# A change to a kernel

A Trainium2 kernel in Tile. Each change is traced through the code before it is run; then its result is given, and at the end why.

## The inputs

From the reference program:

~~~python
D_MODEL = 1024
BATCH = 1
SEQ = 512
DEPTH = 1
CHUNK = 64
D_MIX = D_MODEL
HEAD_DIM = 64
ATT_WIDTH = 3 * D_MIX // 8
ATT_HEADS = ATT_WIDTH // HEAD_DIM
ATT_PAST_CHUNKS = 8
ATT_BAND = (ATT_PAST_CHUNKS + 1) * CHUNK
REL_CLIP = 128
ML_WIDTH = 3 * D_MIX // 8
ML_HEADS = ML_WIDTH // HEAD_DIM
CONV_WIDTH = 4
GLA_WIDTH = D_MIX - ATT_WIDTH - ML_WIDTH
GLA_HEADS = 4
GLA_DV = GLA_WIDTH // GLA_HEADS
GLA_DK = GLA_DV // 2
GLA_KW = GLA_HEADS * GLA_DK
GLA_RANK = 16
GLA_TAU = 16.0
IN_SPLITS = (ATT_WIDTH, ATT_WIDTH, ATT_WIDTH, ATT_WIDTH,
             ML_WIDTH, ML_WIDTH, ML_WIDTH, ML_WIDTH, ML_HEADS, ML_HEADS, ML_WIDTH,
             GLA_KW, GLA_KW, GLA_WIDTH, GLA_RANK, GLA_WIDTH)
D_IN = sum(IN_SPLITS)
EPS = 1e-6
NEG = -1e30
MLA_HEADS = 8
QK_NOPE_DIM = 64
QK_ROPE_DIM = 32
QK_HEAD_DIM = QK_NOPE_DIM + QK_ROPE_DIM
V_HEAD_DIM = 64
Q_LORA_RANK = 256
KV_LORA_RANK = 128
ROPE_THETA = 10000.0
Q_BLOCK = 128
MLA_OUT = MLA_HEADS * V_HEAD_DIM
RWKV_HEADS = 8
def setup_inputs(seed=0):
    out = dict(first_inputs(seed))
    for name, value in second_inputs(seed + 1).items():
        if name != "x":
            out[name + "_2"] = value
    return out
def setup_inputs(seed=0):
    import zlib
    import numpy as np
    out = dict(_drawn_inputs(seed))
    spreads = {}
    factors = {'b_alpha': 2.772,
     'rel_bias': 7.004,
     'q_norm_g_2': 3.966,
     'kv_norm_g_2': 3.301,
     'mla_out_g_2': 4.472,
     'rwkv_w2_2': 8.0,
     'rwkv_a0_2': 4.002,
     'rwkv_a2_2': 4.034,
     'rwkv_k_k_2': 8.0,
     'rwkv_k_a_2': 5.991,
     'rwkv_gn_g_2': 6.605,
     'rwkv_gn_b_2': 7.302,
     'router_b_2': 3.964,
     'exp_b1_2': 8.0,
     'exp_b2_2': 6.427,
     'ln2_g_2': 2.809,
     'ln2_b_2': 2.863}
    for name, (base, spread) in spreads.items():
        noise = np.random.default_rng([zlib.crc32(name.encode()), seed]).standard_normal(out[name].shape)
        drawn = base * np.exp(spread * noise) if base else spread * noise
        out[name] = __import__('jax').numpy.asarray(drawn.astype(out[name].dtype))
    for name, factor in factors.items():
        out[name] = (out[name] * factor).astype(out[name].dtype)
    return out
~~~

## The kernel

This version passes the check below. Parts that the changes do not touch are left out, as marked.

~~~python
import numpy as np
from contextlib import ExitStack
from types import SimpleNamespace
import concourse.bass as bass
from concourse import mybir
F32 = mybir.dt.float32
F32R = mybir.dt.float32r
I32 = mybir.dt.int32
U32 = mybir.dt.uint32
U8 = mybir.dt.uint8
AF = mybir.ActivationFunctionType
OP = mybir.AluOpType
AX = mybir.AxisListType
PSUM = bass.MemoryType.PSUM
P = 128
S = 512
NT = S // P
NI = 2 * NT
D = 1024
KD = D // P
EPS = 1e-6
LN_EPS = 1e-5
GN_EPS = 64e-5
NEG = -1e30
E = 32
# ... lines 26 to 34 stand in the diff
PV = {}
_o = 0
for _n, _w in (("norm_g", 8), ("conv", 24), ("b_alpha", 1), ("bi", 1), ("bf", 1),
               ("mu", 14), ("w0", 4), ("a0", 4), ("k_k", 4), ("k_a", 4), ("r_k", 4), ("emb_g", 8), ("emb_b", 8),
               ("q_g", 2), ("kv_g", 1), ("c", 8), ("ab0", 8), ("ab1", 8), ("ab3", 8), ("ab4", 8), ("ln1_g", 8), ("ln1_b", 8)):
# ... lines 40 to 42 left out
RV = {}
_o = 0
for _n, _w in (("ml_g", 384), ("gla_g", 256), ("final_g", 1024), ("emb_g", 1024), ("emb_b", 1024),
               ("mla_g", 512), ("gn_g", 512), ("gn_b", 512), ("ln1_g", 1024), ("ln1_b", 1024), ("ln2_g", 1024),
               ("ln2_b", 1024), ("router_b", 32), ("ada_b", 6144)):
    RV[_n] = slice(_o, _o + _w)
    _o += _w
RV_N = _o
def constants():
# ... lines 52 to 58 left out
    gm.append(((t // LEVELS[-1] == u // LEVELS[-1]) & (t <= u)).astype(np.float32))
# ... lines 60 to 70 left out
    for n, sz in enumerate((16, 32)):
# ... lines 72 to 75 left out
    c["eye16"] = np.broadcast_to(np.eye(16, dtype=np.float32).reshape(1, 256), (P, 256)).copy()
# ... lines 77 to 85 left out
    c["places"] = np.broadcast_to(np.stack([np.array(PLACES), 32 * np.array(BLOCKS), np.where(e == 0, 2.0 ** 20, 0) - e]),
                                  (P, 3, E)).astype(np.float32)
    c["group"] = (i[:, None] // 32).astype(np.float32)
    c["invf"] = np.broadcast_to((10000.0 ** (-np.arange(0, 32, 2, dtype=np.float64) / 32)).astype(np.float32), (P, 16)).copy()
    return c
class K:
    def __init__(self, tc, nc, I, ctx):
        self.tc, self.nc, self.I, self.ctx = tc, nc, I, ctx
        self.uid = 0
    def pool(self, name, bufs=1, space=None, ctx=None, side=None):
        kw = {} if space is None else {"space": space}
        if side is not None:
            kw["side"] = side
        if space is not bass.MemoryType.DRAM:
            kw["reuse_waits"] = "tile"
        return (ctx or self.ctx).enter_context(self.tc.tile_pool(name=name, bufs=bufs, **kw))
    def t(self, pool, shape, dt=F32, tag=None, bufs=None):
        self.uid += 1
        kw = {}
        if tag is not None:
            kw["tag"] = tag
        if bufs is not None:
            kw["bufs"] = bufs
        return pool.tile(list(shape), dt, name=f"{tag or 't'}_{self.uid}", **kw)
    def unit(self, src, nk, n, parts=None, after=(), gain=None):
# ... lines 111 to 115 left out
        if gain is not None:
            nc.gpsimd.tensor_mul(r, r, gain)
        if parts is None:
# ... lines 119 to 121 left out
        with ExitStack() as order:
            for ins in after:
                order.enter_context(self.tc.issue_after(ins))
            nc.scalar.copy(hi, r)
            nc.vector.tensor_sub(lo, r, hi)
        return hi, lo
    def mm3(self, out, ah, al, bh, bl, first, last):
# ... lines 129 to 131 left out
        return mm(out, al, bh, start=False, stop=last)
    def rsqrt(self, out, x, n, scale, eps):
        self.nc.vector.tensor_scalar(out=out, in0=x, scalar1=scale, scalar2=eps, op0=OP.mult, op1=OP.add)
        return self.nc.gpsimd.tensor_tensor(out=out, in0=out, in1=self.mhalf[:, :n], op=OP.pow)
    def stream(self, ctx, usize, raw, hi, lo, side="right"):
# ... lines 137 to 142 left out
    nc, I = k.nc, k.I
# ... lines 144 to 157 left out
def transpose_split(k, psp, src, nk, hi, lo, scale=None, src_tag=None):
    nc = k.nc
    for kk in range(nk):
        ps = k.t(psp, [P, S], tag="ps")
        for t in range(NT):
            nc.tensor.transpose(ps[:, t * P:(t + 1) * P], src(t, kk), k.ident)
        evac_split(k, ps, hi[:, kk], lo[:, kk], None if scale is None else scale(kk))
def evac_split(k, ps, hi, lo, sc=None):
    nc = k.nc
    if sc is None:
        nc.scalar.copy(hi, ps)
        nc.vector.tensor_sub(lo, ps, hi)
    else:
        nc.scalar.activation(hi, ps, AF.Identity, scale=sc)
        nc.vector.scalar_tensor_tensor(out=lo, in0=ps, scalar=sc, in1=hi.bitcast(F32), op0=OP.mult, op1=OP.subtract)
def block1(k):
    nc, I, tc = k.nc, k.I, k.tc
    st = ExitStack()
    with st:
# ... lines 177 to 182 left out
        y = k.t(yp, [P, NT, D], tag="y")
        w = I["w_in"].rearrange("(k p) n -> p k n", p=P)
        body = ExitStack()
        with body:
# ... lines 187 to 189 left out
            with k.tc.tile_pool(name="x1", bufs=1) as xp:
                junk = k.t(xp, [P, D], tag="junk")
                x = k.t(xp, [P, NT, D], tag="x")
# ... lines 193 to 196 left out
                for t in range(NT):
                    nc.scalar.activation(junk, x[:, t], AF.Square, accum_out=ss[:, t:t + 1])
                    k.rsqrt(rs[:, t:t + 1], ss[:, t:t + 1], 1, 1.0 / D, EPS)
# ... lines 200 to 204 left out
            mod = Mod(k, k.pool("mod", 2, None, mctx, "right"), psb)
            def proj_T(c0, n, evac):
                run_all(proj_T_pieces(c0, n, evac))
            def proj_T_pieces(c0, n, evac):
# ... lines 209 to 211 left out
                for i, (uh, ul) in enumerate(us):
# ... lines 213 to 229 left out
            def proj_tok_pieces(c0, n, evac):
# ... lines 231 to 235 left out
                for i, (uh, ul) in enumerate(us):
# ... lines 237 to 260 left out
        b2 = Block2(k)
# ... lines 262 to 265 left out
        x = k.t(op, [P, NT, D], tag="xr")
        for t in range(NT):
            nc.scalar.dma_start(x[:, t], I["x"][t * P:(t + 1) * P])
        fg = bcast(k, op, "final_g", "fg")
# ... lines 270 to 286 left out
        def finish(ps, t, nh):
            ns = slice(nh * S, (nh + 1) * S)
            xt = x[:, t, ns]
# ... lines 290 to 292 left out
            nc.vector.tensor_mul(xt, xt, fg[:, ns])
            nc.vector.bn_stats(stats[t][:, nh], xt)
            if nh:
                b2.rows(t, x[:, t], stats[t], ss[:, t], ow)
# ... lines 297 to 300 left out
        for n, i in enumerate(order):
# ... lines 302 to 311 left out
        for t in range(NT):
            for i in order:
                product(pss[t], t, i, ur[i])
                if t > 1 and i == order[0]:
                    b2.inputs(t - 2, x[:, t - 2], ow, psp)
            finish(pss[t], t, 1)
        for t in (2, 3):
            b2.inputs(t, x[:, t], ow, psp)
    return b2
def silu2(k, pool, out, ps, n, tag):
    th = k.t(pool, [P, S], tag=tag)[:, :n]
    k.nc.scalar.activation(th, ps, AF.Tanh, scale=0.5)
    k.nc.vector.scalar_tensor_tensor(out=out, in0=th, scalar=1.0, in1=ps, op0=OP.add, op1=OP.mult)
def log_sigmoid(k, pool, out, x, n, rows, bias):
# ... lines 326 to 329 left out
    nc.scalar.activation(a, x, AF.Abs, bias=bias)
    nc.scalar.activation(a, a, AF.Exp, scale=-1.0)
    nc.scalar.activation(a, a, AF.Ln, bias=k.one[rows])
    nc.vector.tensor_scalar(out=m, in0=x, scalar1=bias, scalar2=0.0, op0=OP.add, op1=OP.min)
    nc.vector.tensor_sub(out, m, a)
def gla(k, proj_T, proj_tok, psp, y, ctx, more):
    nc, I = k.nc, k.I
# ... lines 337 to 345 left out
    with k.tc.tile_pool(name="glam", bufs=1) as mp:
# ... lines 347 to 488 left out
def mlstm(k, proj_T, proj_tok, psp, psb, y, mp, mw, more, step, early):
    nc, I = k.nc, k.I
    gctx = ExitStack()
    tp = k.pool("mlt", 1, None, gctx)
    gate = k.t(mp, [P, NT, 38], tag="gate")
    nc.gpsimd.memset(gate, 0.0)
    A = y[:, :, 384:768]
# ... lines 496 to 530 left out
    uT = k.t(mp, [P, NT, 38], tag="uT")
# ... lines 532 to 589 left out
    norm = head_norm(k, mw, num[:, :, :, 0:64], rden.rearrange("p t h -> p (t h)"), A, A, 6, gg)
# ... lines 591 to 597 left out
def attention_inputs(k, a, proj_T_pieces, proj_tok_pieces, ap):
    nc, I = k.nc, k.I
    qk = a.qk = k.t(ap, [P, 6, S], tag="qk")
    v = a.v = k.t(ap, [P, NT, 384], tag="v")
    bias = a.bias = k.t(ap, [P, 6, S], tag="bias")
# ... lines 603 to 617 left out
def attention(k, a, psp, y, aw, step):
    nc = k.nc
    qk, v, bias = a.qk, a.v, a.bias
# ... lines 621 to 638 left out
        st = SimpleNamespace()
# ... lines 640 to 652 left out
    ps = k.t(psp, [P, S], tag="ps")
# ... lines 654 to 697 left out
def bcast(k, pool, name, tag, n=None, off=0, bufs=None, eng=None):
    sl = RV[name]
    n = n or sl.stop - sl.start
    t = k.t(pool, [P, n], tag=tag, bufs=bufs)
    (eng or k.nc.scalar).dma_start(t, k.I["rv"][0:1, sl.start + off:sl.start + off + n].to_broadcast([P, n]))
    return t
# ... lines 704 to 712 left out
    nc, I = k.nc, k.I
# ... lines 714 to 736 left out
        nc.scalar.activation(k.cosn, n, AF.Sin, scale=-1.0, bias=half)
# ... lines 738 to 741 left out
        ps = k.t(psp, [P, S], tag="ps")
# ... lines 743 to 745 left out
class Mod:
# ... lines 747 to 751 left out
        nc.scalar.activation(self.act, c, AF.Tanh, scale=0.5)
# ... lines 753 to 764 left out
        v, kk = divmod(n, KD)
        self.raw.append(k.t(self.pool, [P, D], tag="mraw"))
# ... lines 767 to 780 left out
    def piece(self, v, kk):
# ... lines 782 to 792 left out
        ps = k.t(self.psp, [P, S], tag="ps")
# ... lines 794 to 799 left out
        if v == 5:
            sc, sh = k.modc[:, 2], k.modc[:, 3]
            nc.vector.scalar_tensor_tensor(out=sc, in0=self.cols[:, 2], scalar=1.0, in1=k.pv[:, PV["ab4"]], op0=OP.add, op1=OP.add)
            nc.vector.tensor_mul(sh, sc, k.pv[:, PV["ln1_b"]])
            nc.vector.tensor_mul(sc, sc, k.pv[:, PV["ln1_g"]])
# ... lines 805 to 808 left out
            rows = k.t(self.pool, [P, D], tag="mraw")[:32, :P]
            nc.vector.tensor_copy(rows, ps[:32, :P])
            nc.sync.dma_start(k.modd.rearrange("v (k p) -> (v k) p", p=P), rows)
MR = {n: i for i, n in enumerate(("gt1", "sh2", "sc2", "gt2", "ln1_g", "ln1_b", "emb_g", "emb_b"))}
def mod_rows(k, pool):
# ... lines 814 to 817 left out
    row = lambda sl: k.I["rv"][0, sl].rearrange("(p c) -> p c", p=P)
# ... lines 819 to 825 left out
    sc, sh, g, t = m[:, MR["sc2"]], m[:, MR["sh2"]], m[:, MR["ln1_g"]], b[:, 0]
    nc.vector.tensor_mul(t, m[:, MR["ln1_b"]], sc)
# ... lines 828 to 831 left out
def mod_row(k, pool, name, tag, lo=0, n=D, bufs=None, eng=None):
    t = k.t(pool, [P, n], tag=tag, bufs=bufs)
    v = MR[name]
    (eng or k.nc.scalar).dma_start(t, k.modr[v:v + 1, lo:lo + n].to_broadcast([P, n]))
    return t
def layer_stats(k, pool, x, eps):
    nc = k.nc
    st = k.t(pool, [P, 2, 6], tag="ln_st")
    for j in range(2):
        nc.vector.bn_stats(st[:, j], x[:, j * S:(j + 1) * S])
    mv = k.t(pool, [P, 2], tag="ln_mv")
# ... lines 843 to 849 left out
class Block2:
# ... lines 851 to 860 left out
    def rows(self, t, x, stats, ss, pool):
        k = self.k
        nc = k.nc
        mv = k.t(pool, [P, 2], tag="mv")
# ... lines 865 to 871 left out
        nc.scalar.activation(x, x, AF.Identity, scale=mv[:, 1:2], bias=e[:, 1:2])
        nc.sync.dma_start(self.xd[t * P:(t + 1) * P], x)
    def inputs(self, t, x, pool, psp):
        k = self.k
        nc = k.nc
        if t == 0:
            sc = self.sc = k.t(pool, [P, KD], tag="sc", bufs=1)
            sh = self.sh = k.t(pool, [P, KD], tag="sh", bufs=1)
            nc.vector.scalar_tensor_tensor(out=sc, in0=k.modc[:, 1], scalar=1.0, in1=k.pv[:, PV["emb_g"]], op0=OP.add, op1=OP.mult)
            nc.vector.scalar_tensor_tensor(out=sh, in0=k.modc[:, 1], scalar=1.0, in1=k.pv[:, PV["emb_b"]], op0=OP.add, op1=OP.mult)
            nc.vector.tensor_add(sh, sh, k.modc[:, 0])
        ts = slice(t * P, (t + 1) * P)
        for i in range(2):
            ks = slice(i * 4, i * 4 + 4)
            ps = k.t(psp, [P, S], tag="ps")
            for j in range(4):
                nc.tensor.transpose(ps[:, j * P:(j + 1) * P], x[:, (i * 4 + j) * P:(i * 4 + j + 1) * P], k.ident)
            p3 = ps.rearrange("p (a n) -> p a n", a=4)
            h = k.t(pool, [P, 4, P], tag="hT")
            if i:
                for j in range(4):
                    kk = i * 4 + j
                    nc.scalar.activation(h[:, j], p3[:, j], AF.Identity, scale=self.sc[:, kk:kk + 1], bias=self.sh[:, kk:kk + 1])
            else:
                b3 = lambda a: a[:, ks].unsqueeze(2).to_broadcast([P, 4, P])
                nc.vector.tensor_mul(h, p3, b3(self.sc))
                nc.vector.tensor_add(h, h, b3(self.sh))
            nc.scalar.copy(self.hh[:, ks, ts], h)
            nc.vector.tensor_sub(self.hl[:, ks, ts], h, self.hh[:, ks, ts])
# ... lines 901 to 945 left out
    def residual(self, ctx):
# ... lines 947 to 949 left out
        for nh in range(2):
            ns = slice(nh * S, (nh + 1) * S)
# ... lines 952 to 997 left out
        nc, I = k.nc, k.I
# ... lines 999 to 1033 left out
        k.nc.scalar.activation(out, ps, AF.Identity, scale=self.c["om"][:, f:f + 1])
        k.nc.vector.scalar_tensor_tensor(out=out[:, 1:], in0=ps[:, :S - 1], scalar=k.pv[:, PV["mu"]][:, f:f + 1],
                                         in1=out[:, 1:], op0=OP.mult, op1=OP.add)
    def lora(self):
# ... lines 1038 to 1047 left out
        sh = c["shift"] = k.t(self.rt, [P, 2], tag="shift", bufs=1)
# ... lines 1049 to 1054 left out
        pw, pg, pk = self.proj_T(416 + 1536, 416 + 1664, 416 + 512)
# ... lines 1056 to 1058 left out
        nc.scalar.activation(self.gd, self.gd, AF.Tanh, scale=0.5)
        nc.vector.tensor_scalar(out=self.gd, in0=self.gd, scalar1=0.5, scalar2=0.5, op0=OP.mult, op1=OP.add)
        return pk
    def feature(self, f, km, rm):
# ... lines 1063 to 1067 left out
        T = lambda tag: k.t(rt, [P, S], tag=tag, bufs=1)
        v3 = lambda a: a.rearrange("p (t n) -> p t n", t=NT)
        sq = T("sq")
        nc.scalar.activation(sq, km, AF.Square, scale=k.pv[:, PV["k_k"]][:, f:f + 1])
# ... lines 1072 to 1076 left out
        pw = ps_of()
        nc.tensor.matmul(pw, c["wa2"][0:64, fs], self.wa[0:64], start=True, stop=True)
        th = T("th")
        nc.scalar.activation(th, pw, AF.Tanh, scale=0.5, bias=c["half"][:, f:f + 1])
# ... lines 1081 to 1083 left out
        nc.scalar.activation(ta, pa, AF.Tanh, scale=0.5, bias=c["half"][:, 4 + f:5 + f])
# ... lines 1085 to 1095 left out
        nc.scalar.activation(pd, cs, AF.Exp, scale=-CC, bias=c["shift"][:, 0:1])
# ... lines 1097 to 1121 left out
        kk = T("kh")
# ... lines 1123 to 1132 left out
        ps = k.t(self.psp, [P, S], tag="ps")
# ... lines 1134 to 1177 left out
    def invert(self, f):
# ... lines 1179 to 1183 left out
        T = lambda t: slice(t * P, (t + 1) * P)
# ... lines 1185 to 1225 left out
        py = ps_of()
# ... lines 1227 to 1230 left out
    def chain(self, f):
# ... lines 1232 to 1238 left out
        T = lambda t: slice(t * P, (t + 1) * P)
# ... lines 1240 to 1245 left out
        for t in range(NT):
            mo = k.t(mp, [P, 2, 3, P], tag="mo")
# ... lines 1248 to 1252 left out
            if t % 2 == 0:
                A, B = self.gates(f, t)
            if t < NT - 1:
# ... lines 1256 to 1259 left out
                nc.scalar.copy(kt, ps[:, :2 * P].rearrange("p (a n) -> p a n", a=2))
            yield
            pr = ps_of()
            group = [(hw(a), mo[:, a, 1], q.vt[:, t, hw(a)]) for a in range(2)]
            if state is not None:
                group.append((slice(0, P), q.ar[:, 0, T(t)], state))
            summed(k, pr, group)
            R = k.t(self.rp, [P, P], tag=f"cb{f}")
            nc.scalar.copy(R, pr[:, :P])
# ... lines 1269 to 1276 left out
            if t < NT - 1:
# ... lines 1278 to 1282 left out
                if state is not None:
# ... lines 1284 to 1287 left out
            group = [(hw(a), mo[:, a, 2], q.vt[:, t, hw(a)]) for a in range(2)]
            if state is not None:
                group.append((slice(0, P), q.ar[:, 1, T(t)], state))
            summed(k, po, group + [(hw(a), mo[:, a, 0], SA[:, hw(a)]) for a in range(2)])
            nc.scalar.copy(o[:, t], po[:, :P])
# ... lines 1293 to 1303 left out
    def gates(self, f, t0):
# ... lines 1305 to 1308 left out
        A = k.t(self.mp, [P, 2, P], tag="gA")
        B = k.t(self.mp, [P, 2, P], tag="gB")
        h3 = lambda a: a.rearrange("p t (h d) -> p (t h) d", h=2)
        row = lambda n: c[n][:, fs].unsqueeze(1).to_broadcast([P, 2, P])
# ... lines 1313 to 1317 left out
        nc.vector.tensor_mul(h3(B), h3(q.vt[:, ts]),
                             q.bon[:, ts].rearrange("p t h -> p (t h)").unsqueeze(2).to_broadcast([P, 4, 64]))
        nc.vector.tensor_add(B, B, row("gn_b"))
        nc.vector.tensor_mul(B, pv, B)
        nc.vector.tensor_mul(A, pv, row("gn_g"))
        return A, B
    def group_norm(self, o, A, B):
# ... lines 1325 to 1331 left out
        H = [slice(h * 64, (h + 1) * 64) for h in range(2)]
        for h, hs in enumerate(H):
            nc.scalar.activation(sq, o[:, hs], AF.Square, bias=mean[:, h:h + 1], accum_out=var[:, h:h + 1])
        k.rsqrt(var, var, 2, 1.0 / 64, GN_EPS)
        for h, hs in enumerate(H):
            nc.vector.scalar_tensor_tensor(out=o[:, hs], in0=o[:, hs], scalar=mean[:, h:h + 1], in1=A[:, hs], op0=OP.add, op1=OP.mult)
        for h, hs in enumerate(H):
            nc.vector.scalar_tensor_tensor(out=o[:, hs], in0=o[:, hs], scalar=var[:, h:h + 1], in1=B[:, hs], op0=OP.mult, op1=OP.add)
    def mla_lat(self, lp):
        k = self.k
        nc, I = k.nc, k.I
# ... lines 1343 to 1345 left out
        for ch in range(2):
# ... lines 1347 to 1349 left out
            for i, (uh, ul) in enumerate(us):
# ... lines 1351 to 1358 left out
            for t2 in range(2):
                nc.scalar.copy(lat[:, 2 * t2:2 * t2 + 2, cs], pss[t2][:, :416].rearrange("p (a n) -> p a n", a=2))
        for t in range(NT):
            for j, (a, b) in enumerate(((0, 256), (256, 384))):
# ... lines 1363 to 1370 left out
    def mla_proj(self, ctx):
        k = self.k
        nc, I = k.nc, k.I
        self.mctx = ctx
        ap = self.ap = k.pool("mla", 1, None, ctx, "right")
        self.actx = ExitStack()
        aw = self.aw = k.pool("mlaw", 2, None, self.actx, "right")
        self.cp = k.pool("mlac", 2, None, self.actx, "right")
# ... lines 1379 to 1381 left out
        self.mg = bcast(k, ap, "mla_g", "mla_g")
# ... lines 1383 to 1389 left out
        for j, (a, b, op) in enumerate(((k.cosn, k.sinn, OP.subtract), (k.sinn, k.cosn, OP.add))):
# ... lines 1391 to 1394 left out
        ps = k.t(self.psp, [P, S], tag="ps")
# ... lines 1396 to 1401 left out
        for t in range(NT):
# ... lines 1403 to 1405 left out
            nc.scalar.copy(v[:, t], ps)
    def mla_heads(self, g):
        k = self.k
        nc, I = k.nc, k.I
# ... lines 1410 to 1413 left out
        ps = k.t(self.psp, [P, S], tag="ps")
        k.mm3(ps, uh[:, 0], ul[:, 0], qh[:, 2], ql[:, 2], True, True)
        for a in range(2):
            nc.scalar.copy(kT[0:64, a], ps[a * 64:(a + 1) * 64])
            nc.vector.tensor_copy(kT[64:128, a], k.cst[0:64])
        uh, ul = k.unit(I["w_uq"].rearrange("(k p) n -> p k n", p=P)[:, :, g * 256:(g + 1) * 256], 2, 256)
        for h in range(2):
# ... lines 1421 to 1424 left out
            nc.scalar.copy(qT[0:64, h], ps[0:64])
            nc.vector.tensor_mul(qT[64:128, h], ps[64:128], k.cst[64:128])
        return qT, kT
    def mla_attend(self):
# ... lines 1429 to 1433 left out
        def head(g, i, h, st):
# ... lines 1435 to 1451 left out
            nc.vector.tensor_mul(h3(o, 2), h3(st.po, 2), sums.unsqueeze(2).to_broadcast([P, 2, 64]))
# ... lines 1453 to 1458 left out
            k.rsqrt(rs, rs, 1, 1.0 / S, EPS)
# ... lines 1460 to 1462 left out
        yield from staggered([head(g, i, h, sts[g]) for g in range(4) for i in range(NT) for h in range(2)])
        yield from self.mla_out()
    def mla_out(self):
# ... lines 1466 to 1469 left out
        last = k.t(ap, [P, NT, S], F32R, tag="v")
        mix = [(hi[:, g], lo[:, g]) for g in range(3)] + [(last[:, 0], last[:, 1])]
# ... lines 1472 to 1475 left out
        wp = self.wp = k.pool("mlao", 1, None, self.mctx, "right")
        buf = k.t(ap, [P, NT, S], tag="mixm")
        for nh in range(2):
            ns = slice(nh * S, (nh + 1) * S)
            nc.sync.dma_start(buf[:, nh], k.modr[MR["gt1"]:MR["gt1"] + 1, ns].to_broadcast([P, S]))
        wo = k.I["w_o"].rearrange("(k p) n -> p k n", p=P)
        def units(k0, nh, parts):
            return [k.unit(wo[:, k0 + kk:k0 + kk + 1, nh * S:(nh + 1) * S], 1, S, pp and [a.unsqueeze(1) for a in pp],
                           gain=buf[:, nh:nh + 1] if k0 else None)
                    for kk, pp in enumerate(parts)]
# ... lines 1486 to 1488 left out
        for nh in range(2):
            ns = slice(nh * S, (nh + 1) * S)
            us = units(0, nh, own())
            for t in range(NT):
                ts = slice(t * P, (t + 1) * P)
                x = buf[:, 2 + t % 2]
                nc.sync.dma_start(x, self.base[ts, ns])
                ps = k.t(self.psp, [P, S], tag="ps")
                for kk, (uh, ul) in enumerate(us):
# ... lines 1498 to 1503 left out
                nc.sync.dma_start(self.base[ts, ns], x)
# ... lines 1505 to 1509 left out
        self.us.append(units(4, 1, [(last[:, 2], last[:, 3]), (hi[:, 0], hi[:, 1]), (hi[:, 2], lo[:, 0]), (lo[:, 1], lo[:, 2])]))
    def product(self, t, nh, ps):
        mh, ml = self.mixT[t]
        for kk, (uh, ul) in enumerate(self.us[nh]):
            last = self.k.mm3(ps, mh[:, kk], ml[:, kk], uh[:, 0], ul[:, 0], kk == 0, kk == 3)
        return last.ins
class Tail:
    def __init__(self, k):
        self.k = k
    def setup(self, ctx):
        k = self.k
        nc = k.nc
        mp = self.mp = k.pool("moe", 1, None, ctx, "right")
# ... lines 1523 to 1528 left out
        self.hd = k.t(dp, [S, D], tag="hd")
# ... lines 1530 to 1536 left out
    def ring(self, ctx):
        k = self.k
        k.usize = 2 * D
        if not hasattr(self, "rings"):
            self.rings = [k.pool("rawx", 1, None, ctx, "left")] * EARLY
        else:
            self.rings += [k.pool("rawy", 1, None, ctx, "left")] * (RING - EARLY)
# ... lines 1544 to 1547 left out
        self.k.nc.sync.dma_start(w if len(part.shape) == 2 else w.rearrange("p (h n) -> p h n", h=2), part)
        return w
    def mix_out(self, b):
        k = self.k
        nc, tc = k.nc, k.tc
# ... lines 1553 to 1564 stand in the diff
            self.first = k.t(b.po, [P, P], tag="po")
            def finish(t, nh, ps, r):
                ns = slice(nh * S, (nh + 1) * S)
                x = x3[t][:, ns]
                if nh == 0:
                    r.stats = k.t(pw, [P, 2, 6], tag="bn")
                    r.xT = k.t(pw, [P, KD, P], tag="xT")
                nc.vector.tensor_add(x, x, ps)
                pt = k.t(b.pa, [P, S], tag="pa")
                for j in range(4):
                    nc.tensor.transpose(pt[:, j * P:(j + 1) * P], x[:, j * P:(j + 1) * P], k.ident)
# ... lines 1576 to 1587 stand in the diff
            done = []
            for i in range(n + 4):
                if i < n:
                    ps = k.t(b.pb, [P, S], tag="pb")
                    done.append((ps, b.product(*divmod(i, 2), ps)))
                with tc.issue_after(done[-1][1]):
                    if 1 <= i <= n:
                        t, nh = divmod(i - 1, 2)
                        finish(t, nh, done[i - 1][0], rs[t])
                        if nh:
                            routes.append(self.route(t, rs[t], pw))
                    if i >= n:
                        routes.reverse()
                    routes = [g for g in routes if next(g, routes) is not routes]
            self.after = self.slots(pw, [0], self.first)
    def router(self, psp):
        k = self.k
        nc, I, p = k.nc, k.I, self.mp
        self.rw = k.t(p, [P, KD, E], tag="rws")
        ps = k.t(psp, [P, S], tag="ps")
        with ExitStack() as st:
            rw = k.t(k.pool("rwd", 1, None, st), [P, KD, E], tag="rw")
            nc.scalar.dma_start(rw, I["router_w"].rearrange("(k p) n -> p k n", p=P))
            nc.vector.tensor_mul(self.rw, rw, k.modc[:, 2].unsqueeze(2).to_broadcast([P, KD, E]))
            for kk in range(KD):
                nc.tensor.matmul(ps[:, :E], k.ones, self.rw[:, kk], start=kk == 0, stop=kk == KD - 1)
            for kk in range(KD):
                nc.tensor.matmul(ps[:, E:2 * E], k.modc[:, 3, kk:kk + 1].to_broadcast([P, P]), rw[:, kk], start=kk == 0, stop=kk == KD - 1)
        rb = bcast(k, p, "router_b", "rb")
# ... lines 1617 to 1620 left out
    def biases(self, ctx):
        k = self.k
        self.late = k.pool("late", 1, None, ctx, "right")
        self.b1 = k.t(self.late, [P, 2 * D], tag="b1")
        k.nc.gpsimd.memset(self.b1, 0.0)
        k.nc.scalar.dma_start(self.b1[0:E], k.I["b1"])
    def norm(self, t, r, pool):
        k = self.k
        nc = k.nc
# ... lines 1630 to 1648 stand in the diff
        yield
        pl = k.t(self.psp, [P, S], tag="ps")
        for kk in range(KD):
            nc.tensor.matmul(pl[:, :E], rt.xT[:, kk], self.rw[:, kk], start=kk == 0, stop=kk == KD - 1)
        L = k.t(pool, [P, E], tag="L")
        c = k.t(pool, [P, E], tag="c")
        nc.vector.scalar_tensor_tensor(out=c, in0=self.rsum, scalar=rt.mv[:, 2:3], in1=self.rb, op0=OP.mult, op1=OP.add)
        nc.vector.scalar_tensor_tensor(out=L, in0=pl[:, :E], scalar=rt.mv[:, 1:2], in1=c, op0=OP.mult, op1=OP.add)
# ... lines 1657 to 1674 left out
        nc.scalar.activation(g, v8[:, 0:TOPK], AF.Exp, bias=v8[:, 4:5], accum_out=gs)
        nc.scalar.copy(r.pos[:, t], pp[:, :E])
# ... lines 1677 to 1679 left out
        nc.vector.tensor_mul(tmp, oh, g.unsqueeze(2).to_broadcast([P, TOPK, E]))
# ... lines 1681 to 1684 left out
    def pick(self, pool, ps, e, tiles):
# ... lines 1686 to 1689 left out
        nc.vector.scalar_tensor_tensor(out=pick, in0=r.iota.unsqueeze(1).to_broadcast([P, n, P]), scalar=1.0,
                                       in1=r.pm[:, a:a + n, e:e + 1].to_broadcast([P, n, P]), op0=OP.add, op1=OP.is_equal)
        for i, t in enumerate(tiles):
            nc.tensor.matmul(ps, pick[:, i], r.val[:, t, e], start=t == 0, stop=t == NT - 1)
    def one_hot(self, t, pool):
        r = self.r
        oh = self.k.t(pool, [P, TOPK, E], tag="oh")
        self.k.nc.vector.tensor_tensor(out=oh, in0=r.iota[:, 0:E].unsqueeze(1).to_broadcast([P, TOPK, E]),
                                       in1=r.idf[:, t].unsqueeze(2).to_broadcast([P, TOPK, E]), op=OP.is_equal)
        return oh
    def route_setup(self, pool):
# ... lines 1701 to 1706 left out
        r.before = k.t(pool, [P, NT, E], tag="before")
# ... lines 1708 to 1711 left out
        r.slot = k.t(pool, [P, 2], tag="slot")
# ... lines 1713 to 1728 left out
        self.rows = k.t(pool, [P, E, 4], I32, tag="rows")
        self.gate = k.t(pool, [P, E, 4], tag="gate")
    def slots(self, pool, es, ps=None):
# ... lines 1732 to 1734 left out
        if ps is None:
            ps = k.t(self.psp, [P, S], tag="ps")
            for i, e in enumerate(es):
# ... lines 1738 to 1746 left out
        self.spread_rows(f, n, self.rows[:, es], self.gate[:, es])
        return idx.ins
    def spread_rows(self, f, n, rows, gate):
        k = self.k
        nc = k.nc
        ps = k.t(self.psp, [P, S], tag="ps")
# ... lines 1753 to 1756 left out
        nc.vector.tensor_scalar(out=rows.rearrange("p e b -> p b e"), in0=v[:, :, :, 0], scalar1=4.0, scalar2=self.group,
                                op0=OP.mult, op1=OP.add)
        nc.scalar.copy(gate.rearrange("p e b -> p b e"), v[:, :, :, 1])
    def places_of(self, pool):
# ... lines 1761 to 1787 left out
        for src, dst in ((r.ge, self.gT), (r.pm, mT)):
# ... lines 1789 to 1791 left out
            nc.scalar.copy(dst, pg[W])
        pp = k.t(self.psp, [P, S], tag="ps")
        for i, src in enumerate((self.gT, mT)):
# ... lines 1795 to 1800 left out
    def rest(self, pool):
# ... lines 1802 to 1805 left out
        held = k.t(pool, [E, 1], tag="own")
        nc.vector.tensor_mul(tmp, self.takes[W], self.places[W, 1])
        nc.vector.tensor_reduce(out=held, in_=tmp, axis=AX.X, op=OP.add)
        ps = k.t(self.psp, [P, S], tag="ps")
        nc.tensor.matmul(ps[:, W], held.to_broadcast([E, P]), k.ident[W, W], start=True, stop=True)
        self.held = k.t(pool, [P, E], tag="held")
# ... lines 1812 to 1818 left out
    def make_lists(self, pool):
# ... lines 1820 to 1831 left out
        for t in range(NT):
            tmp = k.t(pool, [P, TOPK, E], tag="tmp")
            nc.vector.tensor_sub(r.pos[:, t], r.pos[:, t], self.held)
            nc.vector.tensor_mul(tmp, self.one_hot(t, pool), r.pos[:, t].unsqueeze(1).to_broadcast([P, TOPK, E]))
# ... lines 1836 to 1841 left out
        for t in range(NT):
            for j in range(TOPK):
# ... lines 1844 to 1846 left out
                for o in scat:
                    tc.declare_no_dep(s.ins, o.ins, reason="each place of the lists is written once")
                scat.append(s)
    def experts(self, ctx):
        k = self.k
        nc, I, tc = k.nc, k.I, k.tc
        self.prev = None
# ... lines 1854 to 1866 stand in the diff
            if j == 0:
                e, takes = 0, k.ident[:, 0:1]
            else:
                e = nc.values_load(self.order[0:1, j:j + 1], engines=[mybir.EngineType.SP], min_val=0, max_val=E - 1)
                takes = self.takes[:, j:j + 1]
            nxt = SimpleNamespace(nb=BLOCKS[j], rows=self.rows[:, j], gate=self.gate[:, j])
            one, nxt.two = self.weight(e)
            then = {}
            if j % 2 == 0 and j + 2 < E:
                then[0] = lambda: self.slots(mw, [j + 2, j + 3])
            if before is not None and before.uT is None:
                then[2] = lambda: self.turn_u(before)
            if j + 1 < E:
                def following():
                    nonlocal x, xg
# ... lines 1882 to 1903 stand in the diff
        self.rest(self.late)
        most = nc.values_load(self.over[0:1, E:E + 1], min_val=0, max_val=S)
        with tc.If(most > 0):
            self.make_lists(mw)
            with tc.For_i(0, E, 1) as e:
# ... lines 1909 to 1914 left out
    def more(self, e, blk):
# ... lines 1916 to 1918 left out
        slots = k.t(self.mw, [P, 2], I32, tag="slots")
        nc.sync.dma_start(slots, self.lists.rearrange("(b p e) two -> b p e two", p=P, e=E)[blk, :, bass.ds(e, 1)]
                          .rearrange("p a two -> p (a two)"))
        takes = k.t(self.mw, [P, 1], tag="pickb")
        nc.vector.tensor_copy(takes, k.ident[:, bass.ds(e, 1)])
        f = k.t(self.mw, [P, 1, 2], tag="f1")
        nc.vector.tensor_copy(f[:, :, 0], slots[:, 0:1])
        nc.vector.tensor_copy(f[:, :, 1], slots[:, 1:2].bitcast(F32))
        rows, gate = (k.t(self.mw, [P, 1, 4], dt, tag=n) for dt, n in ((I32, "rowsb"), (F32, "gateb")))
        self.spread_rows(f, 1, rows, gate)
        x = self.turned(self.gather(slots[:, 0:1]))
        one, two = self.weight(e)
        st = SimpleNamespace(nb=4, rows=rows[:, 0], gate=gate[:, 0], two=two)
# ... lines 1932 to 1934 left out
    def gather(self, slots):
        k = self.k
        xg = k.t(self.mw, [P, D], tag="xg")
        k.nc.gpsimd.indirect_dma_start(out=xg, out_offset=None, in_=self.hd,
                                       in_offset=bass.IndirectOffsetOnAxis(ap=slots, axis=0),
                                       bounds_check=S - 1, oob_is_err=False)
# ... lines 1941 to 1952 stand in the diff
        nc, tc = k.nc, k.tc
        mw = self.mw
        mm = nc.tensor.matmul
        ps = [k.t(self.hp, [P, S], tag="h") for _ in range(st.nb)]
        with ExitStack() as order:
            if self.prev is not None:
                order.enter_context(tc.issue_after(self.prev))
            for i in range(KD):
                if i in then:
                    then[i]()
                w = self.pre.pop(0) if self.pre else self.load(units(i))
                for b in range(st.nb):
                    for c in range(4):
                        last = mm(ps[b][c * 32:(c + 1) * 32], x[:, i, b * 32:(b + 1) * 32], w[:, c * S:(c + 1) * S],
                                  start=i == 0, stop=i == KD - 1)
                if i == KD - 2:
                    pb = k.t(self.psp, [P, S], tag="ps")
                    for c in range(4):
                        mm(pb[c * 32:(c + 1) * 32], takes.to_broadcast([P, 32]), self.b1[:, c * S:(c + 1) * S], start=True, stop=True)
                    bias = k.t(mw, [P, S], tag="bias")
                    nc.scalar.copy(bias, pb)
        self.prev = last.ins
        st.u = [self.swiglu(ps[b], bias) for b in range(st.nb)]
        st.uT = None
    def swiglu(self, ps, bias):
        k = self.k
        nc = k.nc
        mw = self.mw
        h = k.t(mw, [P, S], tag="h")
        nc.vector.tensor_add(h, ps, bias)
        pv = h.rearrange("p (n two) -> p n two", two=2)
        g = k.t(mw, [P, 256], tag="sg")
        l = k.t(mw, [P, 256], tag="sl")
        th = k.t(mw, [P, 256], tag="sth")
        u = k.t(mw, [P, 256], tag="u", bufs=4)
        nc.vector.tensor_scalar_min(g, pv[:, :, 0], LIMIT)
        nc.vector.tensor_scalar(out=l, in0=pv[:, :, 1], scalar1=LIMIT, scalar2=-LIMIT, op0=OP.min, op1=OP.max)
        nc.scalar.activation(th, g, AF.Tanh, scale=0.5 * SWIGLU)
# ... lines 1991 to 1993 left out
    def turn_u(self, st):
        k = self.k
        st.uT = []
        for b0 in range(0, st.nb, 2):
            n = min(2, st.nb - b0)
            ps = k.t(self.psp, [P, S], tag="ps")
            for j in range(2 * n):
# ... lines 2001 to 2007 stand in the diff
        mm = nc.tensor.matmul
        ps = [k.t(self.yp, [P, S], tag="y") for _ in range((st.nb + 1) // 2)]
        of = lambda b: ps[b // 2][:, b % 2 * 256:(b % 2 + 1) * 256]
        with tc.issue_after(self.prev):
            for c in range(4):
                w = (self.pre.pop(0) if self.pre else self.load(st.two(c))).rearrange("p (h n) -> p h n", h=2)
                for h in range(2):
                    for b in range(st.nb):
                        for n in range(4):
                            last = mm(of(b)[n * 32:(n + 1) * 32], st.uT[b][:, h, c * 32:(c + 1) * 32], w[:, h, n * 256:(n + 1) * 256],
                                      start=c + h == 0 and b % 2 == 0,
                                      stop=c == 3 and h == 1 and (b % 2 == 1 or b == st.nb - 1))
        self.prev = last.ins
        yd = self.yd.rearrange("t (n c) -> (t n) c", n=4)
# ... lines 2022 to 2033 stand in the diff
        self.lrow = [mod_row(k, self.mw, name, name, n * S, S, 1, k.nc.gpsimd) for name in ("gt2", "ln1_g", "ln1_b")]
        b2 = k.t(self.mw, [P, S], tag="b2", bufs=1)[0:E]
        k.nc.gpsimd.dma_start(b2, k.I["b2"][:, ns])
        self.lrow.append(b2)
    def last_bias(self, n, t):
        k = self.k
        nc = k.nc
        gt, g, b, b2 = self.lrow
        x = self.x3[t][:, n * S:(n + 1) * S]
        nc.gpsimd.tensor_mul(x, x, g)
        nc.gpsimd.tensor_add(x, x, b)
        ps = k.t(self.psp, [P, S], tag="ps")
        nc.tensor.matmul(ps, self.gT[:, t * P:(t + 1) * P], b2, start=True, stop=True)
        z = k.t(self.mw, [P, S], tag="lbz", bufs=1)
        nc.vector.tensor_mul(z, ps, gt)
# ... lines 2049 to 2065 stand in the diff
            nc.sync.dma_start(ys[t], self.yd[t * P:(t + 1) * P])
# ... lines 2067 to 2083 stand in the diff
                total(t)
            if t:
                norm(t - 1)
def tail(k, t, out):
    with ExitStack() as ctx:
# ... lines 2089 to 2095 left out
def emit(tc, nc, I, out):
    with ExitStack() as ctx:
        k = K(tc, nc, I, ctx)
        setup(k, ctx)
        k.modc = k.t(k.cp, [P, 4, 8], tag="modc")
        dp = k.pool("modd", 1, bass.MemoryType.DRAM)
        k.modd = k.t(dp, [4, D], tag="modd")
        k.modr = k.t(dp, [8, D], tag="modr")
# ... lines 2104 to 2109 left out
def host(inp):
    f = lambda a: np.ascontiguousarray(np.asarray(a))
    col = lambda a: np.asarray(a).reshape(-1, P).T
    pv = np.zeros((P, PV_N), np.float32)
    pv[:, PV["norm_g"]] = col(inp["norm_g"][0])
# ... lines 2115 to 2121 left out
    pv[:, PV["mu"]] = col(mu)
    pv[:, PV["w0"]] = col(g("rwkv_w0_2"))
    pv[:, PV["a0"]] = col(g("rwkv_a0_2"))
    pv[:, PV["k_k"]] = col(g("rwkv_k_k_2"))
    pv[:, PV["k_a"]] = col(g("rwkv_k_a_2"))
    pv[:, PV["r_k"]] = col(g("rwkv_r_k_2"))
    pv[:, PV["emb_g"]] = col(inp["emb_ln_g_2"])
    pv[:, PV["emb_b"]] = col(inp["emb_ln_b_2"])
    pv[:, PV["q_g"]] = col(g("q_norm_g_2"))
    pv[:, PV["kv_g"]] = col(g("kv_norm_g_2"))
    pv[:, PV["c"]] = col(inp["c_2"])
    ab = g("ada_b_2")
    pv[:, PV["ab0"]] = col(ab[0:D])
    for i in (1, 3, 4):
        pv[:, PV["ab%d" % i]] = col(ab[i * D:(i + 1) * D])
    pv[:, PV["ln1_g"]] = col(g("ln1_g_2"))
    pv[:, PV["ln1_b"]] = col(g("ln1_b_2"))
    rv = np.zeros((1, RV_N), np.float32)
    for n, a in (("ml_g", g("ml_norm_g")), ("gla_g", g("gla_norm_g")), ("final_g", inp["final_g"]),
                 ("emb_g", inp["emb_ln_g_2"]), ("emb_b", inp["emb_ln_b_2"]), ("mla_g", g("mla_out_g_2")),
                 ("gn_g", g("rwkv_gn_g_2")), ("gn_b", g("rwkv_gn_b_2")), ("ln1_g", g("ln1_g_2")), ("ln1_b", g("ln1_b_2")),
                 ("ln2_g", g("ln2_g_2")), ("ln2_b", g("ln2_b_2")), ("router_b", g("router_b_2")), ("ada_b", ab)):
        rv[0, RV[n]] = np.asarray(a)
# ... lines 2145 to 2150 left out
    out = {"x": f(inp["x"][0]), "w_in": f(inp["w_in"][0]), "w_out": f(inp["w_out"][0]), "w_alpha": f(inp["w_alpha"][0]),
           "relx": f(relx), "pv": pv, "rv": rv,
# ... lines 2153 to 2155 left out
           "router_w": f(g("router_w_2")), "exp_w1": f(g("exp_w1_2")), "exp_w2": f(g("exp_w2_2").reshape(E, 4, 2, P, D).transpose(0, 1, 3, 2, 4)), "b1": f(g("exp_b1_2")),
           "b2": f(g("exp_b2_2"))}
    out.update(constants())
    return out
def kernel(**inputs):
# ... lines 2161 to 2164 left out
    arrays = {"in_" + n: a for n, a in host(inputs).items()}
    I = {n[3:]: nc.dram_tensor(n, a.shape, mybir.dt.from_np(a.dtype), kind="ExternalInput").ap() for n, a in arrays.items()}
    out = nc.dram_tensor("out", (S, D), F32, kind="ExternalOutput").ap()
# ... lines 2168 to 2170 left out
    return r.results[0]["out"].reshape(1, S, D)
~~~

## The check

Each version is built for the chip and then run in the instruction-level simulator with its race detector on. The run must end, and the outputs must be finite and agree with the reference within bounds. A version can fail by a data race, a semaphore race, a deadlock, NaN or inf, wrong values, a read of memory that it has not written, or a refusal by the build. The simulator fills memory that was never written with NaN and refuses most reads of bytes that still belong to an earlier tile. Tile gives a tile its slot at its first write; tiles of one tag take their slots in the order in which the code first writes them, while other ready work may be reordered; a deadlock over slots is found when the kernel is built. The race detector takes semaphore waits and drains, with what follows from them, as order. Queue order serves between TensorE's matmuls and transposes, except in the row-tile case below; on another engine it does not order a compute instruction's write after an earlier compute instruction's read, whatever the distance. It also counts as data races, when nothing orders them, two engines on one PSUM bank and 32-partition quadrant, reads included; two matmuls from different row tiles of one tiling mode into one bank and quadrant; and two Pool instructions in which different Q7 cores both read or both write the same 16 partitions, the cores being counted from each operand's start partition. A wait on an engine's compute instruction covers its earlier compute instructions. Most reads of SBUF or PSUM bytes last written under another tensor's name are refused, padding included.

## Change 1, to the kernel above

~~~diff
--- before.py
+++ after.py
@@ -26,9 +26,10 @@
 TOPK = 4
 LIMIT = 7.0
 RING = 13
-EARLY = 11
+EARLY = 12
 PLACES = [0] + [r for pair in zip(range(17, E), range(2, 17)) for r in pair]
 PLACES[17:17] = [1]
+PLACES[-2:] = PLACES[:-3:-1]
 BLOCKS = [4 if r == 1 else 3 if r < 17 else 2 for r in PLACES]
 LEVELS = (64, 32, 16, 8)
 SWIGLU = 1.702
@@ -1553,12 +1554,10 @@
         x3 = self.x3 = [k.t(b.mixp, [P, D], tag=f"ar{t}") for t in range(NT)]
         self.yd = b.yd
         with ExitStack() as st:
-            p = k.pool("mo", 1, None, st, "right")
             pw = k.pool("mow", 2, None, st)
             self.psp = b.psp
             for t in range(NT):
                 nc.sync.dma_start(x3[t], b.base[t * P:(t + 1) * P])
-            sc, sh = (mod_row(k, p, n, n) for n in ("sc2", "sh2"))
             one, two = self.weight(0)
             self.loads = -1
             self.pre = [self.load(part) for part in ([one(i) for i in range(KD)] + [two(i) for i in range(4)])[:EARLY]]
@@ -1576,12 +1575,7 @@
                 nc.scalar.copy(r.xT[:, nh * 4:nh * 4 + 4], pt.rearrange("p (a n) -> p a n", a=4))
                 nc.vector.bn_stats(r.stats[:, nh], x)
                 if nh:
-                    scaled = self.norm(t, r, pw)
-                    if t:
-                        with tc.issue_after(scaled):
-                            self.inputs(t - 1, nc.gpsimd, p, sc, sh)
-                    if t == NT - 1:
-                        self.inputs(t, nc.vector, p, sc, sh)
+                    self.norm(t, r, pw)
             n = 2 * NT
             rs = [SimpleNamespace() for _ in range(NT)]
             routes = []
@@ -1630,19 +1624,10 @@
         x = self.x3[t]
         mv = r.mv = k.t(pool, [P, 3], tag="mv")
         nc.vector.bn_aggr(mv[:, 0:2], r.stats)
-        scaled = k.rsqrt(mv[:, 1:2], mv[:, 1:2], 1, 1.0, LN_EPS)
+        k.rsqrt(mv[:, 1:2], mv[:, 1:2], 1, 1.0, LN_EPS)
         nc.vector.scalar_tensor_tensor(out=mv[:, 2:3], in0=mv[:, 0:1], scalar=-1.0, in1=mv[:, 1:2], op0=OP.mult, op1=OP.mult)
         nc.scalar.activation(x, x, AF.Identity, scale=mv[:, 1:2], bias=mv[:, 2:3])
-        return scaled.ins
-    def inputs(self, t, eng, pool, sc, sh):
-        k = self.k
-        nc = k.nc
-        x = self.x3[t]
-        h = k.t(pool, [P, D], tag="h", bufs=2)
-        eng.tensor_mul(h, x, sc)
-        eng.tensor_add(h, h, sh)
-        q = nc.scalar if eng is nc.vector else eng
-        q.dma_start(self.hd[t * P:(t + 1) * P], h)
+        nc.scalar.dma_start(self.hd[t * P:(t + 1) * P], x)
     def route(self, t, rt, pool):
         k = self.k
         nc = k.nc
@@ -1854,13 +1839,17 @@
         self.mw = mw = k.pool("moew", 2, None, ctx, "right")
         xg = [k.t(mw, [P, D], tag="xg") for _ in range(2)]
         for x in xg:
-            nc.gpsimd.memset(x, 0.0)
+            nc.vector.memset(x, 0.0)
         xg = self.gather(self.idx[:, 0:1])
         self.pre += [self.load(self.weight(0)[1](i)) for i in range(EARLY - KD, 4)]
         self.biases(ctx)
         x = self.turned(xg)
         self.places_of(self.late)
         self.slots(mw, [1])
+        self.gt2 = k.t(self.late, [P, 256], tag="gt2q")
+        for n in range(4):
+            v = MR["gt2"]
+            nc.scalar.dma_start(self.gt2[n * 32:(n + 1) * 32], k.modr[v:v + 1, n * 256:(n + 1) * 256].to_broadcast([32, 256]))
         xg = self.gather(self.idx[:, 1:2])
         before = None
         for j in range(E):
@@ -1882,22 +1871,24 @@
                     x = self.turned(xg)
                     if j + 2 < E:
                         xg = self.gather(self.idx[:, j + 2:j + 3])
-                then[4] = following
+                if j:
+                    then[4] = following
             self.up(nxt, x, takes, one, then)
             if before is not None:
                 self.down(before)
             if j == 0:
                 self.turn_u(nxt)
                 self.down(nxt)
+                following()
                 nxt = None
             before = nxt
-            with tc.issue_after(self.behind):
+            with tc.issue_after(self.sc):
                 if j in (2, 10):
                     self.last_rows(j // 8)
                 if j == E - 1:
                     self.final_rows()
             if j in LB:
-                with tc.issue_after(self.behind):
+                with tc.issue_after(self.sc):
                     self.last_bias(*divmod(LB.index(j), NT))
         self.turn_u(before)
         self.down(before)
@@ -1941,12 +1932,19 @@
         return xg
     def turned(self, xg):
         k = self.k
+        col = lambda a, kk: k.modc[:, a, kk:kk + 1]
         x = k.t(self.mw, [P, KD, P], tag="x")
         for i in range(2):
             ps = k.t(self.psp, [P, S], tag="ps")
             for j in range(4):
                 k.nc.tensor.transpose(ps[:, j * P:(j + 1) * P], xg[:, (i * 4 + j) * P:(i * 4 + j + 1) * P], k.ident)
-            k.nc.scalar.copy(x[:, i * 4:i * 4 + 4], ps.rearrange("p (a n) -> p a n", a=4))
+            for j in range(4):
+                kk = i * 4 + j
+                if j % 2:
+                    k.nc.vector.tensor_scalar(out=x[:, kk], in0=ps[:, j * P:(j + 1) * P], scalar1=col(2, kk), scalar2=col(3, kk),
+                                              op0=OP.mult, op1=OP.add)
+                else:
+                    k.nc.scalar.activation(x[:, kk], ps[:, j * P:(j + 1) * P], AF.Identity, scale=col(2, kk), bias=col(3, kk))
         return x
     def up(self, st, x, takes, units, then):
         k = self.k
@@ -2001,7 +1999,7 @@
                 k.nc.tensor.transpose(ps[:, j * P:(j + 1) * P], st.u[b0 + j // 2][:, j % 2 * P:(j % 2 + 1) * P], k.ident)
             uT = k.t(self.mw, [P, 4, P], tag="uT")
             st.uT += [uT[:, 0:2], uT[:, 2:4]][:n]
-            self.behind = k.nc.scalar.copy(uT[:, :2 * n], ps[:, :2 * n * P].rearrange("p (a n) -> p a n", a=2 * n)).ins
+            k.nc.scalar.copy(uT[:, :2 * n], ps[:, :2 * n * P].rearrange("p (a n) -> p a n", a=2 * n))
     def down(self, st):
         k = self.k
         nc, tc = k.nc, k.tc
@@ -2022,12 +2020,13 @@
         done = []
         for b in range(st.nb):
             y = k.t(self.mw, [P, 256], tag="y", bufs=4)
-            nc.scalar.activation(y, of(b), AF.Copy, scale=st.gate[:, b:b + 1])
+            nc.vector.scalar_tensor_tensor(out=y, in0=of(b), scalar=st.gate[:, b:b + 1], in1=self.gt2, op0=OP.mult, op1=OP.mult)
             s = nc.gpsimd.indirect_dma_start(out=yd, out_offset=bass.IndirectOffsetOnAxis(ap=st.rows[:, b:b + 1], axis=0),
                                              in_=y, in_offset=None, bounds_check=4 * S - 1, oob_is_err=False, compute_op=OP.add)
             for o in done:
                 tc.declare_no_dep(s.ins, o.ins, reason="each slot of an expert is another row")
             done.append(s)
+        self.sc = s.ins
     def last_rows(self, n):
         k = self.k
         ns = slice(n * S, (n + 1) * S)
@@ -2049,17 +2048,11 @@
         nc.gpsimd.tensor_add(x, x, z)
     def final_rows(self):
         k = self.k
-        tags = iter(("gt2", "ln1_g", "ln1_b", "b2", "lbz", "last"))
-        self.frow = {}
-        for name in ("gt2", "ln2_g", "ln2_b"):
-            get = mod_row if name in MR else bcast
-            args = (lambda n: (n * S, S)) if name in MR else (lambda n: (S, n * S))
-            self.frow[name] = [get(k, self.mw, name, next(tags), *args(n), 1, k.nc.gpsimd) for n in range(2)]
+        self.frow = [bcast(k, self.mw, name, "xg", eng=k.nc.gpsimd) for name in ("ln2_g", "ln2_b")]
     def final(self, out):
         k = self.k
         nc = k.nc
-        gt2, g, b = (self.frow[n] for n in ("gt2", "ln2_g", "ln2_b"))
-        H = [slice(n * S, (n + 1) * S) for n in range(2)]
+        g, b = self.frow
         ys = []
         for t in range(NT):
             ys.append(k.t(self.rings[t], [P, k.usize], tag=f"raw{t}", bufs=1)[:, :D])
@@ -2067,17 +2060,14 @@
         tiny = k.t(self.mw, [P, NT, 4], tag="tiny", bufs=1)
         def total(t):
             x, y, s = self.x3[t], ys[t], tiny[:, t]
-            for n, ns in enumerate(H):
-                nc.vector.tensor_mul(y[:, ns], y[:, ns], gt2[n])
             nc.vector.scalar_tensor_tensor(out=x, in0=x, scalar=1.0, in1=y, op0=OP.mult, op1=OP.add, accum_out=s[:, 0:1])
             nc.vector.tensor_scalar_mul(s[:, 0:1], s[:, 0:1], -1.0 / D)
             nc.scalar.activation(y, x, AF.Square, bias=s[:, 0:1], accum_out=s[:, 1:2])
         def norm(t):
             x, s = self.x3[t], tiny[:, t]
             k.rsqrt(s[:, 1:2], s[:, 1:2], 1, 1.0 / D, LN_EPS)
-            for n, ns in enumerate(H):
-                nc.vector.scalar_tensor_tensor(out=x[:, ns], in0=x[:, ns], scalar=s[:, 0:1], in1=g[n], op0=OP.add, op1=OP.mult)
-                nc.vector.scalar_tensor_tensor(out=x[:, ns], in0=x[:, ns], scalar=s[:, 1:2], in1=b[n], op0=OP.mult, op1=OP.add)
+            nc.vector.scalar_tensor_tensor(out=x, in0=x, scalar=s[:, 0:1], in1=g, op0=OP.add, op1=OP.mult)
+            nc.vector.scalar_tensor_tensor(out=x, in0=x, scalar=s[:, 1:2], in1=b, op0=OP.mult, op1=OP.add)
             nc.sync.dma_start(out[t * P:(t + 1) * P], x)
         for t in range(NT + 1):
             if t < NT:
~~~

### Trace

1. Hunks in order.
- `EARLY` 11→12: `rawx` covers 12 ring entries, `rawy` 1. The last two `PLACES` swap.
- `mix_out`: pool `mo`, rows `sc2`/`sh2` and their loads go. `finish` calls only `norm`.
- `norm`/`inputs`: `self.hd` receives normalized `x` from the scalar queue. The `h` tile goes.
- `experts`: `xg` memsets move to VectorE. A new `gt2q` tile [128,256] in `late` is filled by four DMAs. `following` for j=0 moves after `down`. The `issue_after` anchor becomes `self.sc`.
- `turned`: scale and shift by `modc[:, 2]`, `modc[:, 3]` at evacuation, split ACT/DVE.
- `turn_u`: `behind` dropped. `down`: `y` = PSUM × gate × gt2 on VectorE; `self.sc` set.
- `final_rows`: two [P, 1024] rows under tag `xg`, with no `bufs`. `final`: no gt2 multiply, whole-row operations.

2. PLACES. `[0]` plus 15 pairs is 31 entries; inserting 1 at index 17 gives 32. The tail is (31, 16). `PLACES[:-3:-1]` yields (16, 31), assigned to the last two. It remains a permutation, and `BLOCKS` is computed afterwards (3, then 2). The `places` constant uses both lists in their new form, so host and kernel agree.

3. EARLY. The prefetch list is 8 `one` + 4 `two` = 12, sliced `[:12]`. In `experts`, `range(12 - 8, 4)` is empty, so `pre` holds all 12 pieces in order. Expert 0 pops 8 in `up`, then 4 in `down`. `ring` gives 12 + 1 = 13 = RING. Space in `mix_out`: +8192 bytes for a ring slot, against sc 4096, sh 4096 and two `h` at 8192 removed, which is net −8192. Later the ring total is still 13 entries. No growth there.

4. Scale and shift. Does `turned` compute what `inputs` did? Before: h = xn·sc + sh by feature. After the transpose the feature is on the partition, chunk kk = i*4+j, and `col(2, kk)` is [P,1]. The printed router multiplies `router_w` by `modc[:, 2]` and adds `modc[:, 3]` on the same normalized x, so those columns are the wanted sc and sh. Both engines read PSUM with fp32 output to SBUF, which is legal. ACT and DVE read one bank; Tile serializes same-bank accesses of two engines. Memset-zero rows now become sh rather than 0 before the matmul, but they are finite and belong to slots with no token, whose scatter is bounds-checked.

5. hd. Who writes it before the gather? `nc.scalar.dma_start(self.hd[...], x)` comes after the in-place activation; x is later modified by `last_bias` on Pool, a write after the DMA's read that Tile tracks. The removed `issue_after(scaled)` was only a placement edge for the removed Pool work. The hd read by `indirect_dma_start` is a tracked dependency on a DRAM tile.

6. gt2 layout. `of(b)` puts output columns n*256:(n+1)*256 on partitions n*32:(n+1)*32. The DMAs write `gt2[n*32:(n+1)*32]` from `modr[gt2, n*256...]`, four groups covering all 128 partitions before the first `down`. The new VectorE op has one PSUM tensor, one SBUF tensor and a pointer scalar: legal. Is gt2 applied once? `total` drops its multiply and `last_bias` still does `ps * gt` only for the bias term. One factor each.

7. Loop order. j=0: `then[0]` makes slots 2, 3; `up`, `turn_u`, `down`, then `following()` turns xg 1 and gathers index 2, already written. j=1: `then[4]`. j=2: `self.sc` was set by j=0's and j=1's down, so it exists before `issue_after(self.sc)`. The anchor is on Pool and traced earlier, so no backward edge arises. j=29 gathers index 31, j=30 turns it. After that no gathered `xg` tile is live in the main loop.

8. `final_rows` at j=31. `bcast(k, self.mw, name, "xg", eng=...)` passes `bufs=None`, so the tag keeps the pool's 2 slots. `ln2_g` (4096 bytes) takes one slot and `ln2_b` the other. Both are written in full by their DMAs. Their readers are `in1=g` and `in1=b` in `final`'s `norm`. Does anything ask for an `xg` slot between?

9. After the E loop stands `with tc.If(most > 0): self.make_lists(mw); with tc.For_i(0, E, 1) as e:`. The overflow routine `more` contains `x = self.turned(self.gather(slots[:, 0:1]))`, and `gather` does `xg = k.t(self.mw, [P, D], tag="xg")`. The call to `more` lies in lines left out after `For_i`, but `e` and `blk` match that loop and no other printed place could use them. Its first `xg` write needs one of two slots, both owned by `frow`.

10. Can `frow` be released first? Its last reads are in `final`, whose x comes from `total`, which reads `ys[t]` loaded from `self.yd`. `more` computes expert results for that same `yd`, so `final` must follow the loop. An If block is scheduled as one unit, so `final` instructions cannot be placed inside it, and the `yd` dependency keeps them from being moved ahead of it. The cycle is: gather in the loop waits for the release of `ln2_g`; that release waits for `norm` in `final`; `norm` waits for `total`, for the `yd` load, and for the loop's scatter. Whether `most` is zero at run time does not matter, since slots are given at build. The former tags (`gt2`, `ln1_g`, `ln1_b`, `b2`, `lbz`, `last`) appear nowhere in `more`, `gather`, `turned`, `up` or `down`, so the old code lacked this cycle.

11. Remaining: `final`'s whole-row operations take [P, 1024] operands throughout. `down`'s `y` is [P, 256] in SBUF. Nothing else fails.

12. The arithmetic rearrangement closes in each place. The slot cycle over tag `xg` is certain on every schedule and is met while the kernel is built, before any simulated access. The forecast is a deadlock over slots, with the unseen call line of `more` as the only remaining doubt.

Verdict before the run: it deadlocks (chance of passing: 7 in 100).

### Result

The version deadlocked.

~~~text
DeadlockException: Deadlock detected!
Tile xg_3195_17734 (needed by I-17593, BassTileConditionalBlock from kernel.py::1897) is waiting for a slot of tag 'xg' of pool 'moew' (bufs=2); all of that tag's slots are held by xg_3159_17471, xg_3160_17473.
If the tiles on a line above must be live at the same time, raise bufs= for their tag or give some of them another tag.
  line 2158, in kernel: with tile.TileContext(nc) as tc:
~~~

## Trying a fix

Steps 8 to 10 found this. In the message, xg_3195_17734 is the overflow gather's tile, needed by conditional block I-17593; xg_3159_17471 and xg_3160_17473 are the `frow` rows holding both slots of tag `xg`. Requesting them in `final` keeps tag, size and whole-row operations.

~~~diff
--- before.py
+++ after.py
@@ -1886,6 +1886,4 @@
                 if j in (2, 10):
                     self.last_rows(j // 8)
-                if j == E - 1:
-                    self.final_rows()
             if j in LB:
                 with tc.issue_after(self.sc):
@@ -2053,4 +2051,5 @@
         k = self.k
         nc = k.nc
+        self.final_rows()
         g, b = self.frow
         ys = []
~~~

The block then asks for `xg` while only expert gathers have used the tag, and their readers come earlier. The two rows follow in program order, after the block's last use, so no slot waits on `final`. The tag keeps two slots of 4096 bytes, so no space is added. The ring tiles of `final` already follow the loop the same way. The doubt is the left-out call order in `tail`, or a second fault that the build hid. Chance of passing: 85 in 100.

The patched version passed the check.

The run confirms that the rows fit after the conditional block; the patched version was not run on a chip. The patch cures the fault and gives up the early loading of the rows beside expert 31's work. The forecast's "only expert gathers have used the tag" is false: `nc.vector.memset(x, 0.0)` writes the first two `xg` tiles. The order in `tail` was a guess at left-out lines.

## Why change 1 failed

The message shows that a tile waits while all slots of its tag are held. Slots are given at build, whatever a condition's run-time value. The earlier kernel was protected by the tags `gt2`, `ln1_g`, `ln1_b`, `b2`, `lbz` and `last`, which no printed line of the overflow path requests.

On a chip. The build stops while the instructions are being ordered, so no program exists and nothing reaches a chip.

The trace in hindsight. Steps 8 to 10 decided it, and they hold. Step 9 rested on the left-out call of `more`; the message, which names the conditional block as needing an `xg` tile, settles that doubt. Recounted: `PLACES` keeps 32 entries, the prefetch is 8 + 4 = 12, and the ring is 12 + 1 = 13. The space change in `mix_out` is +8192 against −16384 bytes, net −8192. Step 4's remark that empty slots are dropped by the bounds check rests on index values in left-out lines. The patched version keeps the changes of steps 2 to 7, and the check passed with them in place.

To carry over. When long-lived tiles are given the tag of a working buffer, count the tag's slots and look for any later request of that tag before their last read, inside conditional blocks and the helpers they call too, even if the block would not run.
